# A change to a kernel

A Trainium2 kernel in raw Bass. Each change is traced through the code before it is run; then its result is given, and at the end why.

## The inputs

From the reference program:

~~~python
D_MODEL = 1024
BATCH = 1
SEQ = 512
DEPTH = 1
CHUNK = 64
GMLP_BLOCK = 128
GMLP_GROUPS = 8
GMLP_WIDTH = D_MODEL
GMLP_GROUP_WIDTH = GMLP_WIDTH // GMLP_GROUPS
HEAD_DIM = 64
N_HEADS = D_MODEL // HEAD_DIM
N_KV_HEADS = 4
WINDOW = 128
WINDOW_CHUNKS = WINDOW // CHUNK
ATTN_WIDTH = N_HEADS * HEAD_DIM
KV_WIDTH = N_KV_HEADS * HEAD_DIM
IN_SPLITS = (GMLP_WIDTH, GMLP_WIDTH, ATTN_WIDTH, KV_WIDTH, KV_WIDTH, D_MODEL, D_MODEL)
IN_WIDTH = sum(IN_SPLITS)
N_GROUPS = 4
EXPERTS_PER_GROUP = 8
N_EXPERTS = N_GROUPS * EXPERTS_PER_GROUP
TOP_K = 2
D_EXPERT = D_MODEL // 2
EPS = 1e-6
NEG_INF = -1e30
kernel_name = "hybrid_gmlp_swa_hmoe_block"
_drawn_inputs = setup_inputs
def setup_inputs(seed: int = 0) -> dict:
    key = jax.random.key(seed)
    ks = jax.random.split(key, 24)
    f32 = jnp.float32
    L = DEPTH
    def nrm(k, shape, scale):
        return jax.random.normal(k, shape, f32) * scale
    return {
        "x": nrm(ks[0], (BATCH, SEQ, D_MODEL), 1.0),
        "norm_mix_g": 1.0 + nrm(ks[1], (L, D_MODEL), 0.02),
        "w_in": nrm(ks[2], (L, D_MODEL, IN_WIDTH), D_MODEL ** -0.5),
        "gate_bias": nrm(ks[3], (L, 2 * D_MODEL), 0.1),
        "gmlp_ln_g": 1.0 + nrm(ks[4], (L, GMLP_WIDTH), 0.02),
        "gmlp_ln_b": nrm(ks[5], (L, GMLP_WIDTH), 0.02),
        "gmlp_w_s": nrm(ks[6], (L, GMLP_GROUPS, GMLP_BLOCK, GMLP_BLOCK), 0.5 * GMLP_BLOCK ** -0.5),
        "gmlp_b_s": 1.0 + nrm(ks[7], (L, GMLP_GROUPS, GMLP_BLOCK), 0.1),
        "attn_sinks": nrm(ks[8], (L, N_HEADS), 0.5),
        "w_branch_a": nrm(ks[9], (L, GMLP_WIDTH, D_MODEL), GMLP_WIDTH ** -0.5),
        "w_branch_b": nrm(ks[10], (L, ATTN_WIDTH, D_MODEL), ATTN_WIDTH ** -0.5),
        "w_out": nrm(ks[11], (L, D_MODEL, D_MODEL), D_MODEL ** -0.5),
        "norm_ffn_g": 1.0 + nrm(ks[12], (L, D_MODEL), 0.02),
        "w_router_group": nrm(ks[13], (L, D_MODEL, N_GROUPS), D_MODEL ** -0.5),
        "b_router_group": nrm(ks[14], (L, N_GROUPS), 0.01),
        "w_router_expert": nrm(ks[15], (L, D_MODEL, N_EXPERTS), D_MODEL ** -0.5),
        "b_router_expert": nrm(ks[16], (L, N_EXPERTS), 0.01),
        "w_gate": nrm(ks[17], (L, N_EXPERTS, D_MODEL, D_EXPERT), D_MODEL ** -0.5),
        "w_up": nrm(ks[18], (L, N_EXPERTS, D_MODEL, D_EXPERT), D_MODEL ** -0.5),
        "w_down": nrm(ks[19], (L, N_EXPERTS, D_EXPERT, D_MODEL), D_EXPERT ** -0.5),
        "norm_final_g": 1.0 + nrm(ks[20], (D_MODEL,), 0.02),
    }
def setup_inputs(seed=0):
    import zlib
    import numpy as np
    out = dict(_drawn_inputs(seed))
    spreads = {}
    factors = {'gmlp_ln_g': 3.913,
     'gmlp_ln_b': 4.912,
     'attn_sinks': 3.509,
     'b_router_group': 4.166,
     'b_router_expert': 3.314,
     'norm_final_g': 2.95}
    for name, (base, spread) in spreads.items():
        noise = np.random.default_rng([zlib.crc32(name.encode()), seed]).standard_normal(out[name].shape)
        drawn = base * np.exp(spread * noise) if base else spread * noise
        out[name] = __import__('jax').numpy.asarray(drawn.astype(out[name].dtype))
    for name, factor in factors.items():
        out[name] = (out[name] * factor).astype(out[name].dtype)
    return out
~~~

## The kernel

This version passes the check below. Parts that the changes do not touch are left out, as marked.

~~~python
from collections import namedtuple
from contextlib import ExitStack
import numpy as np
import concourse.bass as bass
from concourse import mybir
F32 = mybir.dt.float32
F32R = mybir.dt.float32r
BF16 = mybir.dt.bfloat16
F16 = mybir.dt.float16
I32 = mybir.dt.int32
ALU = mybir.AluOpType
ACT = mybir.ActivationFunctionType
AX = mybir.AxisListType
P = 128
EPS = 1e-6
MASKED = -1e30
SPACED = 512.0
KB = 1024
def build_block(nc, x, norm_mix_g, w_in, gate_bias, gmlp_ln_g, gmlp_ln_b, gmlp_w_s, gmlp_b_s,
# ... lines 20 to 22 left out
    _, SEQ, D = x.shape
    TT = SEQ // P
    KT = D // P
# ... lines 26 to 28 left out
    HD = D // H
    KVH = KVW // HD
    REP = H // KVH
    CHUNKS = SEQ // HD
    NG = w_router_group.shape[2]
    NE = w_router_expert.shape[2]
    EPG = NE // NG
    DE = w_gate.shape[3]
    FT = DE // P
    ROWS = 64
# ... lines 39 to 44 left out
    FIXED = 4
# ... lines 46 to 53 left out
    LAST = ITERS - 1
    GATHERS = -(-ITERS // 2)
    OV_ROW = GATHERS * 2 * P
    OVER_AT = FIXED // 2 + 1
# ... lines 58 to 63 left out
    base = -(-nc.sbuf_base // 64) * 64
    def at(name, shape, dt, kb):
        return nc.alloc_sbuf_tensor_at(name, shape, dt, offset=base + int(kb * KB))
# ... lines 67 to 100 left out
    ident = at("ident", [P, P], F32, 218)
    small = at("small", [P, 220], F32, 218.5)
    R = [at(f"R{u}", [P, 8 * DE], F32, kb) for u, kb in enumerate((0, 32, 48, 64, 16, 80, 144, 160))]
    first_gate = at("first_gate", [P, 8 * DE], F32, 8)
    ninth = at("ninth", [P, 8 * DE], F32, 112)
    gate_rest = at("gate_rest", [P, 2 * DE], F32, 200)
    first_down = [at(f"first_down{half}", [P, 4 * DE], F32, kb) for half, kb in enumerate((24, 136))]
# ... lines 108 to 116 stand in the diff
    h_tok = at("h_tok", [P, TT, D], F32, 176)
# ... lines 118 to 122 left out
    onehot = at("onehot", [P, TT, 2 * P], F32R, 192)
# ... lines 124 to 141 left out
    mean_sq, rstd, root_work = col(TT), col(TT), col(TT)
# ... lines 143 to 146 left out
    row_first, row_second = row_both[:, 0:TT], row_both[:, TT:2 * TT]
# ... lines 148 to 156 left out
    sel, cand = (temp(f"route_p{i}", [P, 2, TT, NE]) for i in range(2))
    picked = at("picked", [P, TT, NE], BF16, 205)
    spaced_iota = at("spaced_iota", [P, 2 * P], F32, 204)
# ... lines 160 to 162 left out
    tiles_ov, scan_a, scan_b, delta, count, place, base_row, cap = (temp(f"route_e{i}", [P, NE]) for i in range(8))
# ... lines 164 to 172 left out
    ov_expert = at("ov_expert", [1, OV_TILES], I32, 199.75)
    ov_count = at("ov_count", [1, 1], I32, 199.8125)
# ... lines 175 to 183 stand in the diff
    with ctx:
# ... lines 185 to 187 left out
        bank = low_banks + [by_side[:, side, :] for side in range(2)] + high_banks
        def sem(name):
            return ctx.enter_context(nc.semaphore(name))
        WIDE, TALL = 4, 8
# ... lines 192 to 244 left out
        ident_made, iota_made, route_iotas_made = sem("ident_made"), sem("iota_made"), sem("route_iotas_made")
# ... lines 246 to 265 left out
        hn_hi_ready, hn_lo_ready = sem("hn_hi_ready"), sem("hn_lo_ready")
# ... lines 267 to 270 left out
        slot_loaded = [sem(f"slot_loaded{s}") for s in range(4)]
        up_ahead, down_ahead = sem("up_ahead"), sem("down_ahead")
# ... lines 273 to 277 left out
        main = Line(*(sem(name) for name in Line._fields))
        over = Line(*(sem("over_" + name) for name in Line._fields))
        ysq_summed, y_gained, out_stored = sem("ysq_summed"), sem("y_gained"), sem("out_stored")
        final_g_psum, final_g_ready = sem("final_g_psum"), sem("final_g_ready")
# ... lines 282 to 293 stand in the diff
            if c < Q:
# ... lines 295 to 305 left out
            elif c % 2 == 0:
                eng.wait_ge(half_used, 3 + (c - WO) // 2)
            else:
# ... lines 309 to 315 stand in the diff
            return 4 if i in QUAD_ROUNDS else 2
        steps = [(i, m, a) for i in range(ITERS) for m in range(3) for a in range(experts_of(i) // 2)]
        step_at = {key: k for k, key in enumerate(steps)}
        STEPS_DONE = len(steps)
        LAST_STEPS = (STEPS_DONE - 2, STEPS_DONE - 1)
        FINAL_TOKENS = ((0, 1), (1, 2), (2, 4))
# ... lines 322 to 328 stand in the diff
        def home(k, s):
            if (k, s) in ((NINTH_FROM, 1), (NINTH_TO, 0)):
                return ninth
            if NINTH_FROM < k < NINTH_TO:
                return R[(2 * k + s - 1) % 8]
            return R[0] if k == NINTH_FROM else R[1] if k == NINTH_TO else R[2 * slot_of(k) + s]
# ... lines 335 to 341 stand in the diff
                         (home(k, 0), home(k, 1))) for k in ks]
# ... lines 343 to 350 left out
        def _(sp):
# ... lines 352 to 357 left out
            def flat(w, e):
                return w[0, e].rearrange("(p c) n -> p (c n)", p=P)
            def load_part(k, s, w, e, c0, c1):
                part = slice(c0 * DE, c1 * DE)
# ... lines 362 to 398 left out
            sp.dma_start(hn_rows[0:1, :].rearrange("o (a n) -> (o a) n", n=HD), ident[HD:HD + D // HD, 0:HD]).then_inc(hn_stored, 16)
            wait_unit_used(sp, WO - 2)
            sp.dma_start(first_gate[:, :], flat(w_gate, 0)).then_inc(slot_loaded[0], 16)
            sp.dma_start(first_down[0][:, :], flat(w_down, 0)[:, 0:4 * DE]).then_inc(slot_loaded[2], 16)
            sp.dma_start(R[0][:, 0:4 * DE], flat(w_up, 2)[:, 0:4 * DE]).then_inc(up_ahead, 16)
# ... lines 404 to 408 left out
            sp.dma_start(R[1][:, 0:6 * DE], flat(w_gate, 1)[:, 0:6 * DE]).then_inc(slot_loaded[0], 16)
            sp.dma_start(gate_rest[:, :], flat(w_gate, 1)[:, 6 * DE:8 * DE]).then_inc(slot_loaded[0], 16)
            sp.dma_start(R[1][:, 6 * DE:8 * DE], flat(w_down, 2)[:, 6 * DE:8 * DE]).then_inc(down_ahead, 16)
# ... lines 412 to 427 stand in the diff
                with sp.If(n_over > 0):
# ... lines 429 to 516 left out
        def _(pool):
# ... lines 518 to 523 left out
            pool.iota(row_iota[:, :], pattern=[[1, 2 * P]], base=0, channel_multiplier=0,
                      allow_small_or_imprecise_dtypes=True).then_inc(route_iotas_made, 1)
            pool.iota(expert_iota[:, :], pattern=[[1, NE]], base=0, channel_multiplier=0,
                      allow_small_or_imprecise_dtypes=True).then_inc(route_iotas_made, 1)
            pool.iota(first_row[:, :], pattern=[[ROWS, NE]], base=0, channel_multiplier=0,
                      allow_small_or_imprecise_dtypes=True).then_inc(route_iotas_made, 1)
            pool.iota(ov_iota[:, :], pattern=[[1, NE]], base=0, channel_multiplier=0,
                      allow_small_or_imprecise_dtypes=True).then_inc(route_iotas_made, 1)
            pool.iota(spaced_iota[:, :], pattern=[[int(SPACED), FIXED], [1, ROWS]], base=0, channel_multiplier=0,
                      allow_small_or_imprecise_dtypes=True).then_inc(route_iotas_made, 1)
            pool.iota(spaced_row[:, :], pattern=[[int(SPACED) // P, NE]], base=0, channel_multiplier=0,
                      allow_small_or_imprecise_dtypes=True).then_inc(route_iotas_made, 1)
            pool.memset(all_ones[:, :], 1.0).then_inc(route_iotas_made, 1)
            turns = place_at.rearrange("q (b j) -> q b j", b=RUNS)
            pool.iota(turns[:, :, 0:4], pattern=[[4, RUNS], [1, 4]], base=HEAVY, channel_multiplier=0,
                      allow_small_or_imprecise_dtypes=True).then_inc(route_iotas_made, 1)
            pool.iota(turns[:, :, 4:], pattern=[[HEAVY_RUN, RUNS], [1, HEAVY_RUN]], base=0, channel_multiplier=0,
                      allow_small_or_imprecise_dtypes=True).then_inc(route_iotas_made, 1)
            pool.wait_ge(route_iotas_made, 9)
            pool.affine_select(out=earlier[:, :], in_=all_ones[:, :], compare_op=ALU.is_gt, fill=0.0, base=0,
# ... lines 544 to 564 stand in the diff
                for _ in range(n):
                    pe.matmul(bank[3][:, 0:P], ident[:, :], ident[:, :], start=True, stop=True)
# ... lines 567 to 579 left out
            pe.transpose(bank[0][:, 0:5 * KT], vec_rows[:, :], ident[0:5 * KT, 0:5 * KT]).then_inc(vecs_psum, 1)
# ... lines 581 to 787 left out
            def keep_warm(n):
# ... lines 789 to 795 stand in the diff
                dst = bank[5][:, t * NE:(t + 1) * NE]
# ... lines 797 to 800 left out
            mm.then_inc(ranks_done, 1)
# ... lines 802 to 819 stand in the diff
                for c in range(KT):
                    for t in range(TT):
                        for part in (hn_hi, hn_lo):
                            mm = pe.matmul(bank[PACK_BANKS[c // 2]][:, (c % 2) * 2 * P:(c % 2 + 1) * 2 * P],
                                           part[:, t, c, :], onehot[:, t, :],
                                           start=(t == 0 and part is hn_hi), stop=(t == TT - 1 and part is hn_lo))
                    if c % 2 == 1:
                        mm.then_inc(line.pack_done, 1)
            def gather_half(n):
# ... lines 829 to 833 left out
                mm.then_inc(main.pack_done, 1)
# ... lines 835 to 839 left out
            def project(line, slots, side, dst, done, packed=None, half_done=None, part_of=None, gathered=None):
                for slot in slots:
                    pe.wait_ge(slot.loaded, slot.count)
                n_e = 2 * len(slots)
                w = P // n_e
                for c in range(KT):
                    if gathered is not None and c % 4 == 0:
                        pe.wait_ge(line.pack_b if c else line.pack_a, gathered)
                    if packed is not None and c % 2 == 0:
                        pe.wait_ge(line.pack_b if c // 2 % 2 else line.pack_a, packed + c // 4)
                    for s in range(n_e):
                        mm = pe.matmul(dst[s * w:(s + 1) * w, :], packT[:, side, c, s * w:(s + 1) * w],
                                       part_of(s, c) if part_of else slots[s // 2].tiles[s % 2][:, c * DE:(c + 1) * DE],
                                       start=(c == 0), stop=(c == KT - 1))
                    if half_done is not None and (c == KT // 2 - 1 or half_done is up_half_done and c == KT // 4 - 1):
                        mm.then_inc(half_done, 1)
                mm.then_inc(done, 1)
# ... lines 857 to 869 left out
            def project_down(line, slots, i, added, half_done=None):
                pe.wait_ge(line.actT_ready, i + 1)
                for slot in slots:
                    pe.wait_ge(slot.loaded, slot.count)
                n_e = 2 * len(slots)
# ... lines 875 to 883 stand in the diff
                            for s in range(n_e):
                                w_s = slots[s // 2].tiles[s % 2][:, c * D:(c + 1) * D]
                                if i == s == 0:
                                    w_s = first_down[c // 2][:, c % 2 * D:(c % 2 + 1) * D]
# ... lines 888 to 892 left out
                        if c == FT // 2 - 1:
                            mm.then_inc(half_done, 1)
# ... lines 895 to 933 left out
            def low_final(j):
                n, t, b = FINAL[j]
                pe.matmul(bank[b][:, :], onehotT[LAST % 2][:, t * P:(t + 1) * P], y_lo[:, n * 512:(n + 1) * 512],
# ... lines 937 to 955 stand in the diff
# ... lines 956 to 976 left out
# ... lines 977 to 1017 stand in the diff
                        turn_gathered(n)
                elif odd and i > 1:
                    pe.wait_ge(main.h_added, 8 * i)
                    gather_rows(main, i // 2 + 1)
            last, odd = LAST, LAST % 2
            pe.wait_ge(main.h_added, 8 * (last - 1))
# ... lines 1024 to 1031 left out
            pe.wait_ge(main.silu_ready, last + 1)
            pe.wait_ge(main.onehotT_ready, last + 1)
# ... lines 1034 to 1067 left out
        def _(act):
# ... lines 1069 to 1206 left out
            def scale_h(t):
                act.wait_ge(rstd_ready, t // 2 + 1)
# ... lines 1209 to 1214 stand in the diff
            square_h(1, 2)
# ... lines 1216 to 1226 stand in the diff
            act.activation(r4[5], r4[5], ACT.Exp).then_inc(route_exp, 1)
            def copy_pack(line, g):
                for c in (0, 4):
                    act.wait_ge(line.pack_done, packs_done(line, g) + c // 2 + 1)
                    act.activation(packT[:, :, c:c + 2, :].rearrange("p o c q -> p c o q"),
# ... lines 1232 to 1244 stand in the diff
                act.activation(silu_g[:, :], bank[0][:, :], ACT.Silu).then_inc(line.silu_ready, 1)
# ... lines 1246 to 1259 left out
            def scale_rows(line, i, odd):
# ... lines 1261 to 1267 stand in the diff
                    with act.If(n_over > 0):
                        with act.Fori(0, OV_PAIRS // 2) as g:
                            copy_pack(over, g)
                            for odd in range(2):
                                expert_pair(over, 2 * g + odd, odd)
                        copy_pack(over, OV_PAIRS // 2)
                if i > 2:
                    expert_pair(main, i, i % 2)
                    if i % 2:
# ... lines 1277 to 1300 stand in the diff
            for n in range(2):
# ... lines 1302 to 1311 left out
            def root_y(group):
                part = slice(*FINAL_TOKENS[group])
                act.wait_ge(y_mean_ready, group + 1)
                act.activation(x_root[:, part], mean_sq[:, part], ACT.Sqrt).then_inc(y_root_ready, 1)
# ... lines 1316 to 1338 left out
        def _(dve):
            steps = [0]
            def then(instruction):
                instruction.then_inc(dve_step, 1)
                steps[0] += 1
                dve.wait_ge(dve_step, steps[0])
# ... lines 1345 to 1575 left out
            def norm_h(pair):
                part = slice(2 * pair, 2 * pair + 2)
# ... lines 1578 to 1581 left out
                dve.memset(root_work, 0.0).then_inc(rstd_ready, 1)
# ... lines 1583 to 1591 left out
            add_h(1, 3)
# ... lines 1593 to 1602 stand in the diff
                return a[:, 0:n].unsqueeze(1).to_broadcast([P, TT, n])
            dve.wait_ge(late_loaded, 16 * 5)
            for t in range(TT):
                dve.wait_ge(logits_done, t + 1)
# ... lines 1607 to 1613 stand in the diff
            work = cand[:, 0, :, :]
            def first_of(values, top, chosen, work, n, op=ALU.is_equal):
                then(dve.tensor_tensor(work, values, wide_t(top, n), ALU.is_equal))
# ... lines 1617 to 1635 left out
            def in_all_groups(a, chosen_8):
                return dve.tensor_tensor(a.rearrange("p t (g e) -> p t g e", g=NG),
                                         chosen_8.unsqueeze(2).to_broadcast([P, TT, NG, EPG]),
                                         gcand[:, :, :].unsqueeze(3).to_broadcast([P, TT, NG, EPG]), ALU.is_gt)
            in_all_groups(picked[:, :, :], both_8).then_inc(picked_ready, 1)
            in_all_groups(sel_a, first_8).then_inc(choices_spread, 1)
            in_all_groups(sel_b, second_8).then_inc(choices_spread, 1)
# ... lines 1643 to 1648 stand in the diff
                then(dve.tensor_reduce(rows_of, cand[:, :, :, :], AX.X, ALU.add))
# ... lines 1650 to 1669 stand in the diff
                then(dve.tensor_reduce(p_group, gexp[:, :, :], AX.X, ALU.add))
# ... lines 1671 to 1682 stand in the diff
                                      ALU.is_equal, ALU.mult).then_inc(line.row_step, 1)
                    if t:
                        dve.wait_ge(line.row_step, made + 3 * t)
                    dve.tensor_scalar(weight_b[:, :], numbers[:, :], row_second[:, t:t + 1], w_second[:, t:t + 1],
                                      ALU.is_equal, ALU.mult).then_inc(line.row_step, 1)
                    dve.wait_ge(line.row_step, made + 3 * t + 2)
                    dve.tensor_tensor(weight_a[:, t, :], weight_a[:, t, :], weight_b[:, :], ALU.add).then_inc(line.row_step, 1)
                dve.wait_ge(line.row_step, made + 12)
            def make_onehot(line, g, made):
                make_weights(line, row_iota, made)
                dve.tensor_scalar(onehot[:, :, :], weight_a[:, :, :], 0.0, None, ALU.is_gt).then_inc(line.onehot_ready, 1)
                dve.tensor_scalar(row_both, row_both, -2.0 * P, None, ALU.add).then_inc(line.row_step, 1)
                dve.wait_ge(line.row_step, made + 13)
            def copy_pack(line, g):
                for c in (2, 6):
                    dve.wait_ge(line.pack_done, packs_done(line, g) + c // 2 + 1)
                    dve.tensor_copy(packT[:, :, c:c + 2, :].rearrange("p o c q -> p c o q"),
                                    bank[PACK_BANKS[c // 2]][:, :].rearrange("p (c o q) -> p c o q", c=2, o=2)
                                    ).then_inc(line.pack_b, 1)
# ... lines 1702 to 1715 left out
            def final_rows():
# ... lines 1717 to 1747 left out
                then(dve.tensor_scalar(delta[:, :], delta[:, :], float(ROWS), float(OV_ROW - 2 * P), ALU.mult, ALU.add))
                then(dve.tensor_tensor(delta[:, :], delta[:, :], base_row[:, :], ALU.subtract))
                then(dve.tensor_tensor(delta[:, :], delta[:, :], cap[:, :], ALU.subtract))
                then(dve.tensor_tensor(beyond[:, :, :], beyond[:, :, :], wide_e(delta), ALU.mult))
# ... lines 1752 to 1758 stand in the diff
                then(dve.tensor_scalar(ov_id[:, 0:OV_TILES], ov_id[:, 0:OV_TILES], float(NE - 1), None, ALU.min))
                then(dve.tensor_copy(ov_expert[:, :], ov_id[:, 0:OV_TILES]))
                dve.tensor_copy(ov_count[:, :], sums[0:1, NE - 1:NE]).then_inc(routed, 1)
            def row_weights(line, i, odd):
                dve.wait_ge(line.weights_turned, i + 1)
                dve.tensor_reduce(row_weight[odd], bank[7][:, :], AX.X, ALU.add).then_inc(line.row_weight_ready, 1)
                dve.tensor_scalar(onehotT[odd][:, :], bank[7][:, :], 0.0, None, ALU.is_gt).then_inc(line.onehotT_ready, 1)
            def act_on_rows(line, i):
                dve.wait_ge(line.silu_ready, i + 1)
                dve.wait_ge(line.up_done, i + 1)
# ... lines 1769 to 1778 left out
            def add_rows(line, i):
                for n in range(2):
                    for t in range(TT):
# ... lines 1782 to 1794 stand in the diff
                    sort_experts()
                if i == OVER_AT:
# ... lines 1797 to 1800 left out
                    with dve.If(n_over > 0):
                        dve.memset(root_work, 0.0).then_inc(over_pair_free, 1)
                        dve.tensor_scalar(row_both, row_both, -AHEAD, None, ALU.add).then_inc(over.row_step, 1)
                        dve.wait_ge(over.row_step, 1)
                        with dve.Fori(0, OV_PAIRS // 2) as g:
                            make_onehot(over, g + 1, 13 * g + 1)
                            copy_pack(over, g)
                            for odd in range(2):
# ... lines 1809 to 1814 left out
                                dve.memset(root_work, 0.0).then_inc(over_pair_free, 1)
                        dve.tensor_scalar(row_both, row_both, AHEAD + 2 * P * (1 + OV_PAIRS // 2), None, ALU.add).then_inc(over.row_step, 1)
                        dve.wait_ge(over.row_step, 13 * (OV_PAIRS // 2) + 2)
                        make_onehot(over, OV_PAIRS // 2 + 1, 13 * (OV_PAIRS // 2) + 2)
# ... lines 1819 to 1842 stand in the diff
            dve.wait_ge(main.h_added, 8 * (LAST - 1))
# ... lines 1844 to 1852 left out
            def final_mean(group):
                t0, t1 = FINAL_TOKENS[group]
                part = slice(t0, t1)
                dve.wait_ge(ysq_summed, 4 + t1)
# ... lines 1857 to 1859 left out
            def final_rstd(group):
                part = slice(*FINAL_TOKENS[group])
# ... lines 1862 to 1907 left out
~~~

## The check

Each version is built for the chip and then run in the instruction-level simulator with its race detector on. The run must end, and the outputs must be finite and agree with the reference within bounds. A version can fail by a data race, a semaphore race, a deadlock, NaN or inf, wrong values, a read of memory that it has not written, or a refusal by the build. The simulator fills memory that was never written with NaN and refuses most reads of bytes that still belong to an earlier tile.

## Change 1, to the kernel above

~~~diff
--- before.py
+++ after.py
@@ -108,9 +108,11 @@
     hn = at("hn", [P, TT, KT, P], F32, 96)
     hn_lo = at("hn_lo", [P, TT, KT, P], F32R, 96)
     hn_hi = at("hn_hi", [P, TT, KT, P], F32R, 112)
+    lo_once = at("lo_once", [P, TT, KT, P], F32R, 128)
     hg = at("hg", [P, TT, KT, P], F32, 128)
     hgT = [at(f"hgT{j}", [P, KT, 2 * P], F32, 144 + 8 * j) for j in range(2)]
     packT = at("packT", [P, 2, KT, P], F32, 128)
+    fetched = at("fetched", [P, KT * P], F32, 128)
     rows = at("rows", [P, KT * P], F32, 132)
     y_hi = at("y_hi", [P, D], F32R, 136)
     y_lo = at("y_lo", [P, D], F32R, 140)
@@ -175,9 +177,8 @@
     order = at("order", [1, NE], I32, 199.875)
     place_at = at("place_at", [1, RUNS * (4 + HEAVY_RUN)], F32, 219.375)
     token_number = at("token_number", [P, TT], F16, 219.625)
-    row_token = at("row_token", [P, 3], I32, 219.6875)
-    masks = at("masks", [P, 2, TT, 2 * P], F16, 192)
-    spaced_short = at("spaced_short", [P, 2 * P], F16, 206)
+    row_token = at("row_token", [P, 1], I32, 219.6875)
+    masks = at("masks", [P, 2, TT, P], F16, 192)
     row_short = at("row_short", [P, P], F16, 206.5)
     hn_rows = nc.dram_tensor("hn_rows", [SEQ + 1, D], F32, kind="Internal").ap()
     ctx = ExitStack()
@@ -282,12 +283,13 @@
         y_mean_ready, y_root_ready = sem("y_mean_ready"), sem("y_root_ready")
         y_rstd_ready, last_spread = sem("y_rstd_ready"), sem("last_spread")
         result_low, result_high = sem("result_low"), sem("result_high")
-        ranks_read, first_weights = sem("ranks_read"), sem("first_weights")
+        first_onehot, weights_then_ranks = sem("first_onehot"), sem("weights_then_ranks")
+        highs_read = sem("highs_read")
         hn_ready, hn_stored, masks_ready = (sem(n) for n in ("hn_ready", "hn_stored", "masks_ready"))
         tokens_summed, row_token_ready, rows_landed = (sem(n) for n in ("tokens_summed", "row_token_ready", "rows_landed"))
         rows_left, rows_right, left_turned, right_turned = (
             sem(n) for n in ("rows_left", "rows_right", "left_turned", "right_turned"))
-        ordered, spare_loaded = sem("ordered"), sem("spare_loaded")
+        ordered = sem("ordered")
         gate_half_done, up_half_done, down_half_done = (sem(f"{name}_half_done") for name in ("gate", "up", "down"))
         last_loaded = [sem(f"last_loaded{c}") for c in range(4)]
         def wait_unit_used(eng, c):
@@ -309,7 +311,7 @@
                 eng.wait_ge(dve_tile_done, 16 + 4 * ((c - WO) // 2 + 1))
         PACK_BANKS = (2, 3, 7, 4)
         def packs_done(line, g):
-            return 4 * g - 6 if line is main else 4 * g
+            return 4 * g - 2 if line is main and g else 4 * g
         SPREAD_BANKS = ((2, 3, 5, 6), (7, 0, 1, 2))
         FINAL = ((0, 0, 2), (0, 1, 3), (0, 2, 0), (0, 3, 1), (1, 0, 7), (1, 1, 4), (1, 2, 5), (1, 3, 6))
         def experts_of(i):
@@ -322,7 +324,7 @@
         LAST_PARTS = ((0, 2, 0, 2), (2, 4, 0, 1), (2, 3, 1, 2), (3, 4, 1, 2))
         assert STEPS_DONE % 4 == 0
         NINTH_FROM, NINTH_TO = 4, 9
-        FIRST_LOADED = (48, 32, 32, 48)
+        FIRST_LOADED = (48, 32, 48, 48)
         Slot = namedtuple("Slot", "loaded count tiles")
         def slot_of(k):
             return k if k < NINTH_FROM else (k - 1) % 4
@@ -335,7 +337,7 @@
         LOADED = {k: slot_loaded[k] for k in range(4)}
         LOADED |= {4: up_ahead, 5: down_ahead, 6: slot_loaded[0], 7: slot_loaded[2], 8: slot_loaded[3], 9: up_ahead}
         LOADED |= {k: slot_loaded[slot_of(k)] for k in range(10, STEPS_DONE)}
-        COUNT = dict(enumerate(FIRST_LOADED)) | {4: 64, 5: 96, 6: 80, 7: 64, 8: 64, 9: 64, 10: 64, 11: 64}
+        COUNT = dict(enumerate(FIRST_LOADED)) | {4: 96, 5: 96, 6: 80, 7: 64, 8: 64, 9: 64, 10: 64, 11: 64}
         def slots_of(i, m):
             ks = [step_at[i, m, a] for a in range(experts_of(i) // 2)]
             return [Slot(LOADED[k], sum(COUNT.get(q, 32) for q in range(k + 1) if LOADED[q] is LOADED[k]),
@@ -412,16 +414,20 @@
             sp.dma_start(R[5][:, :], flat(w_down, 1)).then_inc(slot_loaded[2], 16)
             wait_unit_used(sp, UNITS - 2)
             sp.dma_start(R[7][:, 0:4 * DE], flat(w_gate, 3)[:, 0:4 * DE]).then_inc(slot_loaded[3], 16)
-            sp.dma_start(ninth[:, 0:4 * DE], flat(w_up, 3)[:, 0:4 * DE]).then_inc(up_ahead, 16)
             sp.wait_ge(dve_tile_done, 24)
             sp.dma_start(R[7][:, 4 * DE:8 * DE], flat(w_gate, 3)[:, 4 * DE:8 * DE]).then_inc(slot_loaded[3], 16)
-            sp.dma_start(ninth[:, 4 * DE:8 * DE], flat(w_up, 3)[:, 4 * DE:8 * DE]).then_inc(up_ahead, 16)
             for t in range(TT):
                 sp.wait_ge(hn_ready, t + 1)
                 sp.dma_start(hn_rows[1 + t * P:1 + (t + 1) * P, :], hn[:, t, :, :].rearrange("p c q -> p (c q)")).then_inc(hn_stored, 16)
             sp.wait_ge(logits_done, TT)
             sp.dma_start(R[6][:, :], flat(w_gate, 2)).then_inc(slot_loaded[3], 16)
-            sp.dma_start(first_down[1][:, :], flat(w_down, 0)[:, 4 * DE:8 * DE]).then_inc(spare_loaded, 16)
+            for t in range(TT):
+                part = slice(2 * t * DE, 2 * (t + 1) * DE)
+                sp.wait_ge(highs_read, t + 1)
+                sp.wait_ge(hn_lo_ready, t + 1)
+                sp.dma_start(ninth[:, part], flat(w_up, 3)[:, part]).then_inc(up_ahead, 16)
+            sp.wait_ge(main.pack_done, 4)
+            sp.dma_start(first_down[1][:, :], flat(w_down, 0)[:, 4 * DE:8 * DE]).then_inc(slot_loaded[2], 16)
             def load_overflow():
                 sp.wait_ge(routed, 1)
                 n_over = sp.value_load(ov_count[0:1, 0:1], min_val=0, max_val=OV_TILES)
@@ -544,21 +550,14 @@
                                pattern=[[1, P]], channel_multiplier=-1).then_inc(route_iotas_made, 1)
             pool.iota(token_number[:, :], pattern=[[P, TT]], base=1, channel_multiplier=1,
                       allow_small_or_imprecise_dtypes=True).then_inc(route_iotas_made, 1)
-            pool.iota(spaced_short[:, :], pattern=[[int(SPACED), FIXED], [1, ROWS]], base=0, channel_multiplier=0,
-                      allow_small_or_imprecise_dtypes=True).then_inc(route_iotas_made, 1)
             pool.iota(row_short[:, :], pattern=[[1, P]], base=0, channel_multiplier=0,
                       allow_small_or_imprecise_dtypes=True).then_inc(route_iotas_made, 1)
-            def fetch_rows(r):
-                if r:
-                    pool.wait_ge(left_turned, r)
-                    pool.wait_ge(right_turned, r)
-                pool.wait_ge(row_token_ready, r + 1)
-                pool.indirect_dma_start(out=rows[:, :], out_offset=None, in_=hn_rows[:, :],
-                                        in_offset=bass.IndirectOffsetOnAxis(ap=row_token[:, r:r + 1], axis=0)
-                                        ).then_inc(rows_landed, 16)
             pool.wait_ge(hn_stored, 16 * (TT + 1))
-            for r in range(3):
-                fetch_rows(r)
+            pool.wait_ge(main.up_done, 1)
+            pool.wait_ge(row_token_ready, 1)
+            pool.indirect_dma_start(out=fetched[:, :], out_offset=None, in_=hn_rows[:, :],
+                                    in_offset=bass.IndirectOffsetOnAxis(ap=row_token[:, 0:1], axis=0)
+                                    ).then_inc(rows_landed, 16)
         @block.tensor
         def _(pe):
             def idle_products(n):
@@ -789,7 +788,7 @@
                 for _ in range(n):
                     pe.matmul(bank[4][:, :], ident[:, :], h_tok[:, 0, 0:512], start=True, stop=True)
             keep_warm(5)
-            pe.wait_ge(route_iotas_made, 13)
+            pe.wait_ge(route_iotas_made, 12)
             pe.wait_ge(picked_ready, 1)
             pe.wait_ge(h_ready, 2 * TT)
             for t in range(TT):
@@ -802,18 +801,45 @@
             for t in range(TT):
                 mm = pe.matmul(bank[6][:, 0:NE], all_ones[:, :], picked[:, t, :], start=(t == 0), stop=(t == TT - 1))
             mm.then_inc(ranks_done, 1)
-            def number_rows(r, b):
-                cols = slice(r % 2 * P, (r % 2 + 1) * P)
+            def gather_first():
+                def add_part(part, t, c):
+                    last = part is lo_once and t == TT - 1
+                    mm = pe.matmul(bank[PACK_BANKS[c // 2]][:, (c % 2) * 2 * P:(c % 2 + 1) * 2 * P],
+                                   part[:, t, c, :], onehot[:, t, :], start=(part is hn_hi and t == 0 and c % 2 == 0),
+                                   stop=last, skip_group_check=True)
+                    if last and c % 2 == 1:
+                        mm.then_inc(main.pack_done, 1)
+                    if part is hn_hi and c == KT - 1:
+                        mm.then_inc(highs_read, 1)
+                def add_high(t):
+                    pe.wait_ge(first_onehot, t + 1)
+                    pe.wait_ge(hn_hi_ready, t + 1)
+                    for c in range(KT):
+                        add_part(hn_hi, t, c)
+                def add_low(t):
+                    pe.wait_ge(hn_lo_ready, t + 1)
+                    for c in range(KT):
+                        add_part(lo_once, t, c)
+                add_high(0)
+                add_low(0)
+                for t in range(1, TT):
+                    add_high(t)
+                add_low(1)
+                pe.wait_ge(hn_lo_ready, TT)
+                for c in range(KT):
+                    for t in (2, 3):
+                        add_part(lo_once, t, c)
+            def number_rows(b):
                 for t in range(TT):
                     for k in range(2):
-                        pe.wait_ge(masks_ready, 2 * TT * r + 2 * t + k + 1)
-                        mm = pe.matmul(bank[b][:, 0:1], masks[:, k, t, cols], token_number[:, t:t + 1],
+                        pe.wait_ge(masks_ready, 2 * t + k + 1)
+                        mm = pe.matmul(bank[b][:, 0:1], masks[:, k, t, :], token_number[:, t:t + 1],
                                        start=(t == k == 0), stop=(t == TT - 1 and k == 1))
                 mm.then_inc(tokens_summed, 1)
-            def turn_fetched(r, n, b):
-                pe.wait_ge(rows_landed, 16 * (r + 1))
+            def turn_fetched(n):
+                pe.wait_ge(rows_landed, 16)
                 for c in range(4 * n, 4 * n + 4):
-                    mm = pe.transpose(bank[b][:, c % 4 * P:(c % 4 + 1) * P], rows[:, c * P:(c + 1) * P], ident[:, :])
+                    mm = pe.transpose(bank[2 + n][:, c % 4 * P:(c % 4 + 1) * P], fetched[:, c * P:(c + 1) * P], ident[:, :])
                 mm.then_inc((left_turned, right_turned)[n], 1)
             def gather_rows(line, g):
                 pe.wait_ge(line.onehot_ready, g)
@@ -875,9 +901,7 @@
                 w = P // n_e
                 dones = line.y_left, line.down_done
                 if half_done is not None:
-                    if i == 0:
-                        pe.wait_ge(spare_loaded, 16)
-                    else:
+                    if i:
                         pe.wait_ge(line.h_added, added + 1)
                     for c in range(FT):
                         for n in range(2):
@@ -937,19 +961,10 @@
                           start=False, stop=True).then_inc(last_spread, 1)
             def fill(n, b=3):
                 pe.matmul(bank[b][:, 0:n], ident[:, :], h_tok[:, 0, 0:n], start=True, stop=True)
-            for _ in range(3):
-                fill(256, 4)
-            number_rows(0, 0)
-            for _ in range(4):
-                fill(256, 4)
-            number_rows(1, 1)
-            for _ in range(7):
-                fill(256, 4)
-            for n in range(2):
-                turn_fetched(0, n, 2 + n)
+            keep_warm(1)
+            gather_first()
             for i in range(LAST):
                 odd = i % 2
-                side = odd if i > 2 else 0
                 if i == OVER_AT:
                     n_over = pe.value_load(ov_count[0:1, 0:1], min_val=0, max_val=OV_TILES)
                     pe.wait_ge(main.pack_a, 4)
@@ -977,41 +992,38 @@
                     pe.wait_ge(main.h_added, 8 * i)
                 elif i >= 2:
                     pe.wait_ge(main.h_added, 8 * (i - 1))
-                project(main, slots_of(i, 0), side, bank[0], main.gate_done, packed=None if odd or i < 4 else i + 1,
+                project(main, slots_of(i, 0), odd, bank[0], main.gate_done, packed=None if odd or i == 2 else i + 1,
                         half_done=gate_half_done if i < 3 else None, part_of=None if i else first_gate_part,
-                        gathered=i + 1 if i < 4 else None)
+                        gathered=i + 1 if i in (2, 3) else None)
                 if i == 0:
-                    pe.wait_ge(first_weights, 1)
+                    pe.wait_ge(weights_then_ranks, 1)
                 turn_weights(main, odd)
                 if i == 1:
-                    number_rows(2, 2)
-                project(main, slots_of(i, 1), side, bank[1], main.up_done, half_done=up_half_done if i < 2 else None)
+                    number_rows(2)
+                project(main, slots_of(i, 1), odd, bank[1], main.up_done, half_done=up_half_done if i < 2 else None)
                 if i == 1:
-                    pe.wait_ge(row_token_ready, 3)
+                    pe.wait_ge(row_token_ready, 1)
                 if i not in (0, OVER_AT):
                     spread(main, i - 1, 0, 1 - odd)
-                elif i == 0:
-                    for n in range(2):
-                        turn_fetched(1, n, 2 + n)
                 else:
                     fill(512)
                 turn_rows(main, i)
-                if i == OVER_AT:
+                if i in (0, OVER_AT):
                     fill(256)
                 if i not in (0, OVER_AT):
                     pe.wait_ge(main.onehotT_ready, i + 1)
                     spread(main, i - 1, 1, 1 - odd)
                 if i == 0:
-                    pe.wait_ge(ranks_read, 1)
+                    pe.wait_ge(weights_then_ranks, 2)
                 project_down(main, slots_of(i, 2), i, 8 * (i - 1) + 3 if i else None, None if i > 1 else down_half_done)
                 if i == 1:
                     pe.wait_ge(main.h_added, 8 * i)
                     for n in range(2):
-                        turn_fetched(2, n, 2 + n)
+                        turn_fetched(n)
                 if i == 2:
                     pe.wait_ge(main.h_added, 8 * i)
                     pe.wait_ge(main.onehot_ready, 1)
-                    pe.wait_ge(hn_lo_ready, TT)
+                    pe.wait_ge(hn_lo_ready, 2 * TT)
                     for n in range(2):
                         gather_half(n)
                     for n in range(2):
@@ -1209,6 +1221,7 @@
                 act.wait_ge(hg_ready, TT + t + 1)
                 act.activation(hn[:, t, :, :], hg[:, t, :, :], ACT.Copy, scale=rstd[:, t:t + 1]).then_inc(hn_ready, 1)
             def high_h(t):
+                act.wait_ge(hn_ready, t + 1)
                 act.activation(hn_hi[:, t, :, :], hn[:, t, :, :], ACT.Copy).then_inc(hn_hi_ready, 1)
             copy_hgT(0, 0)
             copy_hgT(1, 0)
@@ -1216,11 +1229,15 @@
             scale_h(0)
             scale_h(1)
             square_h(1, 3)
+            high_h(0)
             copy_hgT(2, 0)
+            high_h(1)
             copy_hgT(3, 0)
             copy_hgT(3, 1)
             scale_h(2)
             scale_h(3)
+            high_h(2)
+            high_h(3)
             act.wait_ge(route_sub, 1)
             act.activation(gexp[:, :, :], gexp[:, :, :], ACT.Exp).then_inc(route_exp, 1)
             act.wait_ge(route_sub, 2)
@@ -1232,13 +1249,11 @@
                                    bank[PACK_BANKS[c // 2]][:, :].rearrange("p (c o q) -> p c o q", c=2, o=2),
                                    ACT.Copy).then_inc(line.pack_a, 1)
             def copy_rows(n):
-                act.wait_ge(main.pack_done, n + 1)
+                act.wait_ge(main.pack_done, 4 + n + 1)
                 act.activation(rows[:, n * 512:(n + 1) * 512], bank[2 + n][:, :], ACT.Copy).then_inc((rows_left, rows_right)[n], 1)
-            def copy_turned(r, n, b):
-                act.wait_ge((left_turned, right_turned)[n], r + 1)
-                if 0 < r < 3:
-                    act.wait_ge(main.up_done, r)
-                act.activation(packT[:, r // 3, 4 * n:4 * n + 4, :], bank[b][:, :].rearrange("p (c q) -> p c q", c=4),
+            def copy_turned(side, n, b):
+                act.wait_ge((left_turned, right_turned)[n], side + 1)
+                act.activation(packT[:, side, 4 * n:4 * n + 4, :], bank[b][:, :].rearrange("p (c q) -> p c q", c=4),
                                ACT.Copy).then_inc((main.pack_a, main.pack_b)[n], 1)
             def silu_rows(line, i):
                 act.wait_ge(line.gate_done, i + 1)
@@ -1261,7 +1276,7 @@
                 act.wait_ge(line.row_weight_ready, i + 1)
                 for n in range(2):
                     high_y(line, i, odd, n)
-            copy_turned(0, 0, 2)
+            copy_pack(main, 0)
             for i in range(LAST):
                 if i == OVER_AT:
                     n_over = act.value_load(ov_count[0:1, 0:1], min_val=0, max_val=OV_TILES)
@@ -1277,24 +1292,22 @@
                         copy_pack(main, i // 2 + 1)
                     continue
                 silu_rows(main, i)
-                if i == 0:
-                    copy_turned(1, 0, 2)
                 if i == 2:
                     act.wait_ge(main.up_done, 3)
                     high_h(0)
                     high_h(1)
                 copy_actT(main, i)
-                if i == 1:
-                    copy_turned(2, 0, 2)
                 if i == 2:
                     high_h(2)
                     high_h(3)
                 scale_rows(main, i, i % 2)
+                if i == 1:
+                    copy_turned(0, 0, 2)
                 if i == 2:
                     for n in range(2):
                         copy_rows(n)
                     for n in range(2):
-                        copy_turned(3, n, 2 + n)
+                        copy_turned(1, n, 2 + n)
             act.wait_ge(main.gate_done, LAST + 1)
             act.activation(silu_g[:, :], bank[0][:, :], ACT.Silu).then_inc(main.silu_ready, 1)
             act.wait_ge(final_g_psum, 1)
@@ -1593,10 +1606,12 @@
             gain_h(1, 3)
             copy_hgT(2)
             norm_h(1)
-            def low_h(t):
-                dve.wait_ge(hn_hi_ready, t + 1)
-                dve.tensor_tensor(hn_lo[:, t, :, :], hn[:, t, :, :], hn_hi[:, t, :, :].bitcast(F32),
+            def low_h(lo, t, made):
+                dve.wait_ge(hn_hi_ready, made + t + 1)
+                dve.tensor_tensor(lo[:, t, :, :], hn[:, t, :, :], hn_hi[:, t, :, :].bitcast(F32),
                                   ALU.subtract).then_inc(hn_lo_ready, 1)
+            low_h(lo_once, 0, 0)
+            low_h(lo_once, 1, 0)
             def wide_t(a, n):
                 return a.unsqueeze(2).to_broadcast([P, TT, n])
             def wide_e(a, n=NE):
@@ -1607,7 +1622,7 @@
                 dve.scalar_tensor_tensor(out=logits[:, t, :], in0=bank[t][:, 0:NR], scalar=rstd[:, t:t + 1], in1=b_router[:, :],
                                          op0=ALU.mult, op1=ALU.add).then_inc(logits_ready, 1)
             dve.wait_ge(logits_ready, TT)
-            dve.wait_ge(route_iotas_made, 13)
+            dve.wait_ge(route_iotas_made, 12)
             glog, elog = logits[:, :, 0:NG], logits[:, :, NG:NR]
             gmax, best, p_group, v1, v2, gap = r4[:6]
             sel_a, sel_b = sel[:, 0, :, :], sel[:, 1, :, :]
@@ -1643,6 +1658,10 @@
             dve.tensor_tensor(gexp[:, :, :], glog, wide_t(gmax, NG), ALU.subtract).then_inc(route_sub, 1)
             dve.tensor_tensor(gap, v2, v1, ALU.subtract).then_inc(route_sub, 1)
             rows_of = row_both.rearrange("p (k t) -> p k t", k=2)
+            def pick_rows_of(values, t0, t1):
+                then(dve.tensor_tensor(cand[:, :, t0:t1, :], sel[:, :, t0:t1, :],
+                                       values[:, t0:t1, :].unsqueeze(1).to_broadcast([P, 2, t1 - t0, NE]), ALU.mult))
+                then(dve.tensor_reduce(rows_of[:, :, t0:t1], cand[:, :, t0:t1, :], AX.X, ALU.add))
             def pick_rows(values):
                 then(dve.tensor_tensor(cand[:, :, :, :], sel[:, :, :, :],
                                        values.unsqueeze(1).to_broadcast([P, 2, TT, NE]), ALU.mult))
@@ -1650,20 +1669,34 @@
             dve.wait_ge(choices_spread, 2)
             dve.wait_ge(ranks_done, 1)
             ranks = bank[5][:, 0:TT * NE].rearrange("p (t e) -> p t e", t=TT)
-            def mask_rows(r, numbers):
-                cols = slice(r % 2 * P, (r % 2 + 1) * P)
+            def first_rows(t):
+                dve.tensor_scalar(onehot[:, t, :], spaced_iota[:, :], row_first[:, t:t + 1], None,
+                                  ALU.is_equal).then_inc(main.row_step, 1)
+            def second_rows(t):
+                dve.wait_ge(main.row_step, t + 1)
+                dve.scalar_tensor_tensor(out=onehot[:, t, :], in0=spaced_iota[:, :], scalar=row_second[:, t:t + 1],
+                                         in1=onehot[:, t, :].bitcast(F32), op0=ALU.is_equal,
+                                         op1=ALU.add).then_inc(first_onehot, 1)
+            pick_rows_of(ranks, 0, 1)
+            first_rows(0)
+            second_rows(0)
+            pick_rows_of(ranks, 1, TT)
+            first_rows(1)
+            first_rows(2)
+            second_rows(1)
+            first_rows(3)
+            second_rows(2)
+            second_rows(3)
+            for t in range(2, TT):
+                low_h(lo_once, t, 0)
+            def mask_rows():
                 for t in range(TT):
                     for k, row in enumerate((row_first, row_second)):
-                        dve.tensor_scalar(masks[:, k, t, cols], numbers[:, cols], row[:, t:t + 1], None,
+                        dve.tensor_scalar(masks[:, k, t, :], row_short[:, :], row[:, t:t + 1], None,
                                           ALU.is_equal).then_inc(masks_ready, 1)
-            def number_rows(r, b):
-                dve.wait_ge(tokens_summed, r + 1)
-                dve.tensor_copy(row_token[:, r:r + 1], bank[b][:, 0:1]).then_inc(row_token_ready, 1)
-            pick_rows(ranks)
-            mask_rows(0, spaced_short)
-            number_rows(0, 0)
-            mask_rows(1, spaced_short)
-            number_rows(1, 1)
+            def number_rows(b):
+                dve.wait_ge(tokens_summed, 1)
+                dve.tensor_copy(row_token[:, :], bank[b][:, 0:1]).then_inc(row_token_ready, 1)
             def first_group_weights():
                 dve.wait_ge(route_exp, 2)
                 dve.tensor_scalar(v1, gap, 1.0, None, ALU.add)
@@ -1671,12 +1704,12 @@
                 then(dve.tensor_tensor(v1, v1, p_group, ALU.mult))
                 then(dve.reciprocal(w_first, v1))
                 then(dve.tensor_tensor(w_second, gap, w_first, ALU.mult))
-                make_weights(main, spaced_iota, 0)
-                dve.memset(root_work, 0.0).then_inc(first_weights, 1)
+                make_weights(main, spaced_iota, 4)
+                dve.memset(root_work, 0.0).then_inc(weights_then_ranks, 1)
                 then(dve.tensor_copy(rank[:, :, :], ranks))
                 dve.wait_ge(ranks_done, 2)
-                dve.tensor_copy(count[:, :], bank[6][:, 0:NE]).then_inc(ranks_read, 1)
-                dve.wait_ge(ranks_read, 1)
+                dve.tensor_copy(count[:, :], bank[6][:, 0:NE]).then_inc(weights_then_ranks, 1)
+                dve.wait_ge(weights_then_ranks, 2)
             def make_weights(line, numbers, made):
                 for t in range(TT):
                     dve.tensor_scalar(weight_a[:, t, :], numbers[:, :], row_first[:, t:t + 1], w_first[:, t:t + 1],
@@ -1752,7 +1785,7 @@
                 then(dve.tensor_tensor(em[:, :, :], rank[:, :, :], wide_e(base_row), ALU.add))
                 then(dve.tensor_tensor(em[:, :, :], em[:, :, :], beyond[:, :, :], ALU.add))
                 pick_rows(em[:, :, :])
-                mask_rows(2, row_short)
+                mask_rows()
                 then(dve.tensor_tensor(ov_cmp[:, :, :], sums[0:1, :].unsqueeze(1).to_broadcast([1, OV_TILES, NE]),
                                        ov_iota[:, 0:OV_TILES].unsqueeze(2).to_broadcast([1, OV_TILES, NE]), ALU.is_le))
                 then(dve.tensor_reduce(ov_id[:, 0:OV_TILES], ov_cmp[:, :, :], AX.X, ALU.add))
@@ -1782,13 +1815,11 @@
                         dve.wait_ge(line.spread_done, 8 * i + TT * n + t + 1)
                         part = h_tok[:, t, n * 512:(n + 1) * 512]
                         dve.tensor_tensor(part, bank[SPREAD_BANKS[n][t]][:, :], part, ALU.add).then_inc(line.h_added, 1)
-            def copy_right(r, b):
-                dve.wait_ge(right_turned, r + 1)
-                if r:
-                    dve.wait_ge(main.up_done, r)
+            def copy_right(b):
+                dve.wait_ge(right_turned, 1)
                 dve.tensor_copy(packT[:, 0, 4:8, :], bank[b][:, :].rearrange("p (c q) -> p c q", c=4)).then_inc(main.pack_b, 1)
             AHEAD = 2.0 * P * (GATHERS - OVER_AT // 2 - 1)
-            copy_right(0, 3)
+            copy_pack(main, 0)
             for i in range(LAST):
                 if i == 0:
                     first_group_weights()
@@ -1819,24 +1850,23 @@
                         copy_pack(over, OV_PAIRS // 2)
                 row_weights(main, i, i % 2)
                 if i == 1:
-                    number_rows(2, 2)
+                    number_rows(2)
                 if i % 2:
-                    make_onehot(main, i // 2 + 1, 13 * (i // 2 + 1) - 1)
+                    make_onehot(main, i // 2 + 1, 13 * (i // 2 + 1) + 3)
                 act_on_rows(main, i)
                 if i == 0:
-                    copy_right(1, 3)
                     final_rows()
                 elif i != OVER_AT:
                     if i > 1:
                         dve.wait_ge(main.h_added, 8 * (i - 1))
                     add_rows(main, i - 1)
-                if i == 1:
-                    copy_right(2, 3)
                 if i == 2:
                     dve.wait_ge(hn_stored, 16 * (TT + 1))
                     for t in range(TT):
-                        low_h(t)
+                        low_h(hn_lo, t, TT)
                 low_y(main, i, i % 2)
+                if i == 1:
+                    copy_right(3)
                 if i % 2 and i > 1:
                     copy_pack(main, i // 2 + 1)
             row_weights(main, LAST, LAST % 2)
~~~

### Trace

1. The hunks, in order.
- Buffers: `lo_once` (16 KiB at 128) and `fetched` (4 KiB at 128) are added; `row_token` and `masks` shrink; `spaced_short` goes.
- Semaphores: `first_onehot`, `weights_then_ranks`, `highs_read` replace `ranks_read`, `first_weights`, `spare_loaded`.
- `packs_done`: main becomes 4g-2 for g>0. `FIRST_LOADED[2]` goes 32 to 48 and `COUNT[4]` 64 to 96.
- SP: `ninth` loads in four parts, later; `first_down[1]` counts on `slot_loaded[2]`.
- Pool: one iota fewer, one fetch instead of three, into `fetched`.
- PE: `gather_first` fills banks 2, 3, 7, 4; `number_rows` and `turn_fetched` run once; `side` becomes `odd`.
- ACT: early `high_h`, `copy_pack(main, 0)`, `copy_turned` by side.
- DVE: early `low_h`, split `pick_rows_of`, `first_rows`/`second_rows`, shifted `row_step` counts, later `copy_right`.

2. Iota count. Before `pool.wait_ge(route_iotas_made, 9)` nine increments are printed. Then come `affine_select`, `token_number` and `row_short`: 12. PE and DVE now wait 12. Closed.

3. `lo_once` lies on `hg` (128 to 144). Could `low_h(lo_once, t, 0)` overwrite `hg` that is still needed? It waits `hn_hi_ready` t+1. ACT's `high_h(t)` waits `hn_ready` t+1, so `scale_h(t)` has read `hg[t]`. For t=0 and 1, the DVE has already passed `copy_hgT(2)`, whose PE transposes follow those of tokens 0 and 1. For t=2 and 3, it has passed `logits_done`, behind every hgT copy. Closed.

4. `hn_hi` (112 to 128) is now written early. Who held those bytes? The former `ninth` loads waited for unit `UNITS - 2` and for `dve_tile_done` 24. `high_h(0)` stands after `square_h(1, 3)`. The count 24 is the last of the eight out-projection tiles, the one `add_h(1, 3)` finishes, which a square of that tile must follow. The body of `square_h` is left out, but its operand is that tile. No conflict shows.

5. `onehot` on the DVE. `pick_rows_of(ranks, 0, 1)` gives `cand` [P,2,1,NE] and reduces to `rows_of[:, :, 0:1]`; the second call covers 1 to 3. Both end in `then`, so the row numbers have landed. `row_step` in order: first_rows(0)=1, second_rows(0) waits 1; first_rows(1)=2, first_rows(2)=3, second_rows(1) waits 2; first_rows(3)=4, second_rows(2) waits 3 and second_rows(3) waits 4. Each wait covers its writer. `first_onehot` reaches 4 in token order. `second_rows` has two SBUF tensors on all partitions, both starting in quadrant 0, so the Trainium skill's different-quadrant hang does not arise.

6. `row_step` afterwards. `make_weights(main, spaced_iota, 4)` ends at 16. `make_onehot` at i=1 takes 13*1+3=16 and leaves 29; at i=3 it takes 13*2+3=29. Counts agree.

7. The PSUM flags of `gather_first`. Each bank holds two 256-column groups, both open. Would the second clear the first? `start=(part is hn_hi and t == 0 and c % 2 == 0)` sets it only on the even c. The Trainium skill's PSUM page states that `first_mm` clears the bits of the whole bank over the written quadrants, and that a matmul without it overwrites where the bit is clear. So c=0 clears bank 2, c=1 overwrites columns 256 to 511, and t=1, 2, 3 accumulate on both. c=2/3, 4/5 and 6/7 do the same in banks 3, 7 and 4. The columns are disjoint. This is the page's permitted idiom.

8. Bank owners before it. Banks 2 and 3 held logits, which the DVE read before `first_onehot`, waited for by `add_high(0)`. Bank 4 was only warmed by PE. hgT copies precede the logits. Ranks stay in bank 5 and counts in bank 6; `weights_then_ranks` 2 guards them before `project_down`, as the DVE's `count` copy is the second increment.

9. `packT` (128 to 136) lies on `lo_once` tokens 0 and 1. ACT copies bank 2 at `pack_done` 1, while PE may be on bank 3. Is a read of tokens 0 or 1 still ahead? The PE order is high 0, low 0, highs 1 to 3, low 1, then for each c tokens 2 and 3. The first `pack_done` comes after c=1, t=3, and the skill says matmuls complete in program order. Only tokens 2 and 3, at 136 to 144, remain; `packT` ends at 136. Closed by the loop order.

10. `first_down[1]` occupies 136 to 144. SP waits `main.pack_done` 4, attached to the last read of `lo_once`. Its increment makes `slot_loaded[2]` 48: first half 16, `R[5]` 16, this 16. Step k=2 waits 48 in `project_down`, replacing `spare_loaded`. Later `y_hi`/`y_lo` writes follow that projection.

11. `ninth` part t is 1024 floats, 4 KiB, exactly `hn_hi[t]`. SP waits `highs_read` t+1 (after c=7 of that token) and `hn_lo_ready` t+1, covering both readers. The increments rise from 32 to 64, hence `COUNT[4]` 96. Nothing in `gather_first` waits for these DMAs, so no cycle forms.

12. Pack counts. ACT's `copy_pack(main, 0)` waits 1 and 3 and brings `pack_a` to 2; the DVE waits 2 and 4 and brings `pack_b` to 2. At i=0 `packed=1` demands 1 and 2 on each. i=1 uses side 1, the same gather's second half. i=2 demands 3, given by `copy_turned(0, 0, 2)` and `copy_right(3)`; i=3 demands 4, from side 1. `gather_half` makes `pack_done` 6, matching `copy_rows` (5, 6) and `packs_done(main, 2)`=6. At i=4 `packed=5` is met by `copy_pack(main, 2)`.

13. `fetched` (128 to 132) is packT side 0. Pool waits `main.up_done` 1, after both projections of i=0; i=1 reads side 1 at 132 to 136. `copy_turned(0, 0, 2)` overwrites only `fetched` columns 0 to 511, after `left_turned`; `copy_right` overwrites the rest after `right_turned`. `rows` (132 to 136) is written at i=2, when side 1 has been consumed. Closed.

14. `masks` (192 to 194) lies on `onehot`. `final_rows` runs after the DVE's `copy_pack` waited `pack_done` 4, so all `onehot` reads are over. At i=1 `number_rows(2)` waits `tokens_summed` before `make_onehot` rewrites the bytes. Eight `masks_ready` increments serve waits 1 to 8. Bank 2 is reused only after `row_token_ready` 1.

15. Second use of `hn_hi`. At i=2 ACT waits `up_done` 3, after `ninth` was consumed at i=1 and, as step 9, again by the up projection of i=2. `low_h(hn_lo, t, TT)` waits 5 to 8 and PE waits `hn_lo_ready` 8. `hn` itself is untouched until then.

16. Tail of i=1. PE finishes `project_down`, waits `h_added` 8, then transposes. The DVE gives 8 in `add_rows(0)` before `low_y` and `copy_right`; ACT's `scale_rows` needs only the finished projection and the DVE's row weights. No cycle. `fill(512)` at i=0 writes bank 3, whose copy PE awaited as `pack_b` 1; bank 7 for `turn_weights` is covered by `pack_a` 2.

17. Values. The old fetch copied rows; the new sum of high and low parts against a 0/1 matrix gives the same rows up to the rounding of the low part, and empty columns give zero, like dummy row 0. Operands are written as F32R under F32R names.

18. No fault was found. The riskiest access is the `packT` copy over `lo_once`, closed by finishing tokens 0 and 1 before the first `pack_done`. Residual risk lies in left-out lines: earlier users of 112 to 128 and the builder's handling of `skip_group_check`. The forecast is a pass.

Verdict before the run: it passes the check (chance of passing: 87 in 100).

### Result

The version passed the check. It also gave the right result on a Trainium2 chip.

## Why change 1 passed

A near version failed with a data race:

~~~text
RaceCondition: Single-core race (core 0)
WRITE(ninth_100) without proper synchronization with prior op READ(hn_hi_106) which is DVE instruction #454, but this WRITE is only synchronized with DVE instructions through #452. The current op is SDMA packets on HWDGE queue of SP (qSPDynamicHW) engines 0,1,2,3,4,5,6,7,8,9,10,11,12,13,14,15 (#96 on engine 0).
Prior Instruction I-7541 : DVE TensorTensor wait:S[hn_hi_ready]>=3 out=[dt.float32r@lo_once_107_set+2048:[[4096, 128], [1, 1024]]] in=[dt.float32@hn_104_set+2048:[[4096, 128], [1, 1024]], dt.float32@hn_hi_106_set+2048:[[4096, 128], [1, 1024]]] op=AluOpType.subtract  update:S[hn_lo_ready]++1
[cut]
~~~

From that version to this one:

~~~diff
--- before.py
+++ after.py
@@ -425,4 +425,5 @@
                 part = slice(2 * t * DE, 2 * (t + 1) * DE)
                 sp.wait_ge(highs_read, t + 1)
+                sp.wait_ge(hn_lo_ready, t + 1)
                 sp.dma_start(ninth[:, part], flat(w_up, 3)[:, part]).then_inc(up_ahead, 16)
             sp.wait_ge(main.pack_done, 4)
~~~

The tightest place is the reload of `ninth`, which lies on the same bytes as `hn_hi`: 16 KiB at 112. Part t of the load, `slice(2 * t * DE, 2 * (t + 1) * DE)`, is 1024 floats, exactly `hn_hi` of token t. Those bytes have two readers: the PE in `add_high(t)`, and the DVE in `low_h(lo_once, t, 0)`. The deciding rule, from the code and the message, is that an overwrite must be ordered after every reader, directly or through a count whose engine had itself waited for that reader. `highs_read` counts PE reads only; `sp.wait_ge(hn_lo_ready, t + 1)` covers the DVE.

The near version lacked that second wait. Its message names the DVE subtract waiting `hn_hi_ready` >= 3 and reading `hn_hi` at +2048, so token 2. The SP write was ordered with the DVE only through #452, while the reader is #454. That fits the code: `highs_read` 3 implies `first_onehot` 3, likely #452, the `second_rows(2)` instruction; `second_rows(3)` and then `low_h` of token 2 follow. The DVE subtracts for tokens 0 and 1 stand earlier, before the one-hot work. The write is likely part t=2, though the message does not give its index. The passing version also gave the right result on the chip.

The trace in hindsight. The forecast was right. Step 11 decided it: it names both waits on `ninth` and says they cover both readers, which is what the near run confirms. Recomputed: part size 4 KiB, `up_ahead` 96, `slot_loaded[2]` 48, `row_step` 4, 16 and 29, `pack_done` 4 then 6, twelve increments of `route_iotas_made`. 

Step 4 rested on a guess at the left-out `square_h`; steps 3 and 8 rested partly on left-out `hgT` lines. The pass found no race there in the simulator, and the run settles that the builder accepts `skip_group_check=True` here.

To carry over. When a load is moved over a buffer that two engines read, check for each reader that the load is ordered after it, for example by a wait on its own completion, on a later compute count of its engine, or on a count whose engine had waited for one of these; here a count from the PE did not cover the DVE's later read of the same token.
